# A change to a kernel

A Trainium2 kernel in Tile for eight cores. Each change is traced through the code before it is run; then its result is given, and at the end why.

## The inputs

From the reference program:

~~~python
D_MODEL = 2048
BATCH = 1
SEQ = 256
DEPTH = 1
D_FF = 5504
SSD_D_INNER = 2048
SSD_HEAD_DIM = 64
SSD_HEADS = SSD_D_INNER // SSD_HEAD_DIM
SSD_GROUPS = 4
SSD_HEADS_PER_GROUP = SSD_HEADS // SSD_GROUPS
SSD_STATE = 128
SSD_CONV = 4
SSD_CHUNK = 128
SSD_CONV_DIM = SSD_D_INNER + 2 * SSD_GROUPS * SSD_STATE
S5_WIDTH = 1024
S5_GROUP_SIZE = 16
S5_GROUPS = S5_WIDTH // S5_GROUP_SIZE
S5_STATE = 64
OFF_XBC = SSD_D_INNER
OFF_DT = OFF_XBC + SSD_CONV_DIM
OFF_U = OFF_DT + SSD_HEADS
OFF_GATES = OFF_U + S5_WIDTH
IN_COLS = OFF_GATES + 2 * D_MODEL
N_ADA = 9
EPS = 1e-6
kernel_name = "hybrid_ssd_s5_gated_macaron_block"
~~~

The reference program's inputs, by name, type and shape, before any split over the cores:

~~~text
x: bfloat16 [1, 256, 2048]
c: bfloat16 [1, 2048]
w_ada: bfloat16 [1, 2048, 18432]
b_ada: bfloat16 [1, 18432]
norm_ffn1: bfloat16 [1, 2048]
w_ffn1_in: bfloat16 [1, 2048, 11008]
w_ffn1_out: bfloat16 [1, 5504, 2048]
norm_mix: bfloat16 [1, 2048]
w_in: bfloat16 [1, 2048, 10272]
conv_w: bfloat16 [1, 4, 3072]
conv_b: bfloat16 [1, 3072]
dt_bias: bfloat16 [1, 32]
a_log: bfloat16 [1, 32]
d_ssd: bfloat16 [1, 32]
ssd_norm_w: bfloat16 [1, 2048]
w_a_proj: bfloat16 [1, 2048, 2048]
s5_lambda_re: bfloat16 [1, 64, 64]
s5_lambda_im: bfloat16 [1, 64, 64]
s5_b_re: bfloat16 [1, 64, 64, 16]
s5_b_im: bfloat16 [1, 64, 64, 16]
s5_c_re: bfloat16 [1, 64, 16, 64]
s5_c_im: bfloat16 [1, 64, 16, 64]
s5_d: bfloat16 [1, 64, 16]
s5_log_dt: bfloat16 [1, 64]
w_b_glu: bfloat16 [1, 1024, 4096]
w_out: bfloat16 [1, 2048, 2048]
norm_ffn2: bfloat16 [1, 2048]
w_ffn2_in: bfloat16 [1, 2048, 11008]
w_ffn2_out: bfloat16 [1, 5504, 2048]
norm_final: bfloat16 [2048]
~~~

## The kernel

This version passes the check below. Parts that the changes do not touch are left out, as marked.

~~~python
import math
from concourse import mybir
import concourse.bass as bass
import concourse.tile as tile
BF = mybir.dt.bfloat16
F32 = mybir.dt.float32
HF = mybir.dt.float16
I32 = mybir.dt.int32
AF = mybir.ActivationFunctionType
ALU = mybir.AluOpType
AX = ("core_a", "core_b", "hbm")
D = 2048
FF = 5504
FL = 688
FP = 704
EPS = 1e-6
OFF_XBC = 2048
OFF_DT = 5120
OFF_U = 5152
OFF_G = 6176
MAGIC = 12582912.0
TWO_PI = 6.2831850
HID_S = 1.0 / 64
SND_S = 1.0 / 16
XG_S = 1.0 / 16
DEPTH = 3
class InOrder:
    def __init__(self, tc, eng):
        self.tc, self.eng = tc, eng
    def __getattr__(self, name):
        f = getattr(self.eng, name)
        def call(*args, **kwargs):
            return self.tc.keep_in_program_order(f(*args, **kwargs))
        return call
def input_shard_spec():
    return {
        "w_ffn1_out": (None, AX, None),
        "w_ffn2_out": (None, AX, None),
        "w_a_proj": (None, None, AX),
        "w_out": (None, None, AX),
        "norm_ffn1": (None, AX),
        "norm_mix": (None, AX),
# ... lines 43 to 57 left out
def kernel(tc, ins, outs):
    nc = tc.nc
    out = outs[0]
    V, S, G, T = (InOrder(tc, e) for e in (nc.vector, nc.scalar, nc.gpsimd, nc.tensor))
    Q = InOrder(tc, nc.sync)
    pid = nc.partition_id()
    pid_g = pid // 2
    def spdma(o, i):
        return Q.dma_start(out=o, in_=i)
    big = []
    gate = [None]
    def wdma(o, i, ahead=None):
        d = Q.dma_start(out=o, in_=i)
        depth = DEPTH if ahead is None else ahead
        if len(big) >= depth:
            tc.add_manual_dep(d.ins, big[-depth].ins.name,
                              mybir.DependencyInfo(mybir.DependencyClass.Sync, mybir.DependencyReason.DATA),
                              reason="bounded queue")
        if gate[0] is not None:
            tc.add_manual_dep(d.ins, gate[0].ins.name,
                              mybir.DependencyInfo(mybir.DependencyClass.Sync, mybir.DependencyReason.DATA),
                              reason="leave the queues to an exchange")
            gate[0] = None
        big.append(d)
        return d
    with (
        tc.sbuf_pool(name="cst", bufs=1) as cst,
        tc.sbuf_pool(name="wts", bufs=1) as wts,
        tc.sbuf_pool(name="rcv", bufs=1) as rcv,
        tc.sbuf_pool(name="act", bufs=1) as act,
        tc.psum_pool(name="ps", bufs=1) as psp,
        nc.allow_non_contiguous_dma(reason="small parameter loads"),
    ):
        def tmp(shape, dt, name, tag="tmp", bufs=5):
            return act.tile(shape, dt, name=name, tag=tag, bufs=bufs)
        def small(shape, dt, name):
            return cst.tile(shape, dt, name=name)
        def acc(name, shape=(128, 512), dt=F32):
            return psp.tile(list(shape), dt, name=name, tag="acc", bufs=5)
        def msc(name, shape=(128, 512), dt=F32):
            return psp.tile(list(shape), dt, name=name, tag="msc", bufs=3)
        RS = rcv.tile([128, 8, 2, 256], HF, name="RS")
        R1 = rcv.tile([128, 8, 2, 258], HF, name="R1")
        R2 = rcv.tile([128, 8, 2, 258], HF, name="R2")
        mods1 = rcv.tile([128, 8, 4], F32, name="mods1")
        ssg = [rcv.tile([128, 8, 2], F32, name=f"ssg{i}") for i in range(4)]
        sems_n = 24
        coll = tc.collective(
            replica_groups=[list(range(8))],
            shared_outs=[RS[:], R1[:], R2[:], mods1[:]] + [t[:] for t in ssg],
            sems=sems_n,
        )
        with coll as cc:
            sem_i = [0]
            def bcast(o, i, acq=None, **pat):
                s = cc.sems[sem_i[0]]
                sem_i[0] += 1
                inc = cc.remote_dma_broadcast_einops(o, i, remote_sem=s, **pat)
                cc.wait_inc(s, 16, acquire=[o if acq is None else acq])
            ident = small([128, 128], BF, "ident")
            ones_bf = small([128, 128], BF, "ones_bf")
            V.memset(ones_bf[:], 1.0)
            G.affine_select(out=ident[:], in_=ones_bf[:], pattern=[[-1, 128]], base=0,
                            channel_multiplier=1, compare_op=ALU.is_equal, fill=0.0)
            ones_f = small([128, 128], F32, "ones_f")
            V.memset(ones_f[:], 1.0)
            ident_f = small([128, 128], F32, "ident_f")
            G.affine_select(out=ident_f[:], in_=ones_f[:], pattern=[[-1, 128]], base=0,
                            channel_multiplier=1, compare_op=ALU.is_equal, fill=0.0)
            ident_h = small([128, 128], HF, "ident_h")
            V.tensor_copy(ident_h[:], ident[:])
            mhalf = small([128, 8], F32, "mhalf")
            V.memset(mhalf[:], -0.5)
            xt = [tmp([128, 2048], BF, f"xt{i}") for i in range(2)]
            prA = small([36, 128], BF, "prA")
            spdma(prA[0:16, :], ins["c"][0].rearrange("(k p) -> k p", p=128))
            spdma(prA[34:36, :], ins["norm_ffn1"][0].rearrange("(k p) -> k p", p=128))
            wdma(xt[0][:], ins["x"][0, 0:128, :])
            wdma(xt[1][:], ins["x"][0, 128:256, :])
            bv = ins["b_ada"][0].rearrange("(m d) -> m d", d=2048)
            for h in range(2):
                spdma(prA[16 + 9 * h:25 + 9 * h, :], bv[:, bass.ds(pid * 256 + 128 * h, 128)])
            wadav = ins["w_ada"][0].rearrange("(k p) c -> p k c", p=128)
            def load_ada(m):
                ts_ = []
                for q in range(2):
                    t = wts.tile([128, 8, 256], BF, name=f"ada{m}_{q}", tag="ada", bufs=4)
                    for e in range(2):
                        wdma(t[:, 4 * e:4 * e + 4, :],
                             wadav[:, 8 * q + 4 * e:8 * q + 4 * e + 4, bass.ds(pid * 256 + 2048 * m, 256)], 4)
                    ts_.append(t)
                return ts_
            def load_ffn_in(w, nm, hook=None):
                return list(load_ffn_in_gen(w, nm, hook))
            def load_ffn_in_gen(w, nm, hook=None):
                wv = w[0].rearrange("(k p) c -> p k c", p=128)
                for q in range(4):
                    t = wts.tile([128, 4, 1440], BF, name=f"{nm}_{q}", tag="big", bufs=6)
                    for e in range(2):
                        for ab in range(2):
                            wdma(t[:, 2 * e:2 * e + 2, 752 * ab:752 * ab + FL],
                                 wv[:, 4 * q + 2 * e:4 * q + 2 * e + 2, bass.ds(pid * FL + FF * ab, FL)])
                            if hook:
                                hook()
                    yield t
            def pad_ffn_in(ts_):
                for t in ts_:
                    V.memset(t[:, :, FL:FP], 0.0)
                    V.tensor_copy(t[:, :, 704:752], t[:, :, 1392:1440])
            def load_ffn_out(w, nm):
                t = wts.tile([128, 6, 2048], BF, name=nm, tag="outw", bufs=1)
                if nm == "wo1":
                    G.memset(t[:, 5, :], 0.0)
                wv = w[0, 0:640, :].rearrange("(k p) c -> p k c", p=128)
                for q in range(5):
                    for e in range(2):
                        wdma(t[:, q, 1024 * e:1024 * e + 1024], wv[:, q, 1024 * e:1024 * e + 1024], 4)
                wdma(t[0:48, 5, :], w[0, 640:688, :])
                if nm == "wo2":
                    wdma(t[48:128, 5, :], w[0, 560:640, :])
                return t
# ... lines 179 to 185 left out
            pend = []
            def prow(key, n, src):
                rowsB[key] = cur[0]
                pend.append((prB[cur[0]:cur[0] + n, :], src))
                cur[0] += n
# ... lines 191 to 225 left out
            def hook():
                for _ in range(2):
                    nxt = next(pend_i, None)
                    if nxt is not None:
                        spdma(*nxt)
# ... lines 231 to 238 left out
            modc = small([128, 9, 2], F32, "modc")
            def ada_mod(m):
                ps = msc(f"psm{m}", (128, 2))
                for h in range(2):
                    for k in range(16):
                        T.matmul(ps[:, h:h + 1], lhsT=wada[m][k // 8][:, k % 8, 128 * h:128 * h + 128],
                                 rhs=c_act[:, k:k + 1], start=(k == 0), stop=(k == 15))
                for h in range(2):
                    V.tensor_tensor(out=modc[:, m, h:h + 1], in0=ps[:, h:h + 1],
                                    in1=colA[:, 16 + 9 * h + m:17 + 9 * h + m], op=ALU.add)
            def gain(name, norm_col, m):
                g = small([128, 2], F32, name)
                V.scalar_tensor_tensor(out=g[:], in0=modc[:, m, :], scalar=1.0, in1=norm_col,
                                       op0=ALU.add, op1=ALU.mult)
                return g
            def ffn1_in(h, w_in, hid):
                V.memset(hid[:, 5, :], 0.0)
                pss = [acc(f"pf1_{j}", (128, 2, 256)) for j in range(5)]
                def group(j, q):
                    for ab in range(2 if j < 5 else 1):
                        c0 = 752 * ab + 128 * j
                        for k in range(4 * q, 4 * q + 4):
                            T.matmul(pss[j][:, ab, :], lhsT=w_in[q][:, k % 4, c0:c0 + 128], rhs=h[:, k, :],
                                     start=(k == 0 and ab == 0), stop=(k == 15), skip_group_check=True)
# ... lines 263 to 295 left out
            def x_part(q):
                ps = acc(f"psx{q}", (128, 2, 256))
                for kk in range(2):
                    for i in range(2):
                        k = 2 * q + kk
                        T.matmul(ps[:, kk, 128 * i:128 * i + 128], lhsT=xt[i][:, 128 * k:128 * k + 128],
                                 rhs=dgx[:, i, :], start=True, stop=True)
                dst = xnT[q // 4][:, 2 * (q % 4):2 * (q % 4) + 2, :]
                if q % 2 == 0:
                    S.copy(out=dst, in_=ps[:])
                else:
                    V.tensor_copy(dst, ps[:])
# ... lines 308 to 317 left out
            h1 = act.tile([128, 16, 256], HF, name="h1", tag="h", bufs=1)
# ... lines 319 to 326 left out
            hid1 = act.tile([128, 6, 256], HF, name="hid1", tag="hid", bufs=1)
            f1 = ffn1_in(h1, wf1, hid1)
            next(f1)
            KORD = [2 * r + hf for hf in range(2) for r in range(8)]
            def ffn2_tools(R, w_in):
                pf = {}
                def part(j, ab, half):
                    if half == 0:
                        pf[j, ab] = acc(f"pf2_{j}{ab}", (128, 257))
                    c0 = 752 * ab + 128 * j
                    for r in range(8):
                        k = 2 * r + half
                        T.matmul(pf[j, ab][:], lhsT=w_in[k // 4][:, k % 4, c0:c0 + 128], rhs=R[:, r, half, 0:257],
                                 start=(half == 0 and r == 0), stop=(half == 1 and r == 7))
                return pf, part
            EARLY = [(0, 0), (0, 1), (1, 0), (1, 1), (2, 0)]
            def ffn2_in(pf, part, rs_fn, w_in):
                hid = act.tile([128, 6, 256], HF, name="hid2", tag="hid", bufs=1)
                V.memset(hid[:, 5, :], 0.0)
                for n, (j, ab) in enumerate(EARLY):
                    part(j, ab, 1)
                    if n == 0:
                        rst = rs_fn()
                for j in range(6):
                    pair = []
                    for ab in range(2 if j < 5 else 1):
                        if (j, ab) not in pf:
                            part(j, ab, 0)
                            part(j, ab, 1)
                        pair.append(pf[j, ab])
                    sa = tmp([128, 256], F32, f"sa2_{j}", tag="sa", bufs=3)
                    ta = tmp([128, 256], F32, f"ta2_{j}", tag="ta", bufs=2)
                    bi = tmp([128, 2], F32, f"bi2_{j}", tag="bi", bufs=3)
                    if j < 5:
                        pa, pb = pair[0][:, 0:256], pair[1][:, 0:256]
                        V.tensor_copy(bi[:, 0:1], pair[0][:, 256:257])
                        V.tensor_scalar(out=bi[:, 1:2], in0=pair[1][:, 256:257], scalar1=HID_S, scalar2=None, op0=ALU.mult)
                        V.tensor_tensor(out=ta[:], in0=pa, in1=rst[:], op=ALU.mult)
                        S.activation(out=sa[:], in_=ta[:], func=AF.Silu, bias=bi[:, 0:1])
                        tb = tmp([128, 256], F32, f"tb2_{j}", tag="ta", bufs=2)
                        V.scalar_tensor_tensor(out=tb[:], in0=pb, scalar=HID_S, in1=rst[:], op0=ALU.mult, op1=ALU.mult)
                        V.scalar_tensor_tensor(out=hid[:, j, :], in0=tb[:], scalar=bi[:, 1:2], in1=sa[:],
                                               op0=ALU.add, op1=ALU.mult)
                    else:
                        ps = pair[0]
                        V.tensor_copy(bi[:, 0:1], ps[:, 256:257])
                        V.tensor_tensor(out=ta[:], in0=ps[:, 0:256], in1=rst[:], op=ALU.mult)
                        V.tensor_scalar(out=ta[64:112, :], in0=ta[64:112, :], scalar1=bi[64:112, 0:1], scalar2=HID_S,
                                        op0=ALU.add, op1=ALU.mult)
                        S.activation(out=sa[64:112, :], in_=ta[0:48, :], func=AF.Silu, bias=bi[0:48, 0:1])
                        V.tensor_tensor(out=hid[0:48, j, :], in0=ta[64:112, :], in1=sa[64:112, :], op=ALU.mult)
                return hid
            def ffn_out(tag, hid, w_out, fill=None):
                for half in range(2):
                    snd = tmp([128, 8, 256], HF, f"snd{tag}{half}")
                    pos = [acc(f"po{tag}{half}{s2}", (128, 2, 256)) for s2 in range(4)]
                    def mm(s2, e, j):
                        c0 = 256 * (2 * s2 + e) + 128 * half
                        T.matmul(pos[s2][:, e, :], lhsT=w_out[:, j, c0:c0 + 128], rhs=hid[:, j, :],
                                 start=(j == 0 and e == 0), stop=(j == 5), skip_group_check=True)
                    if half == 0:
                        for j in range(5):
                            for s2 in range(4):
                                for e in range(2):
                                    mm(s2, e, j)
                    for s2 in range(4):
                        for e in range(2):
                            for j in range(5 if half == 0 else 0, 6):
                                mm(s2, e, j)
                        if s2 % 2 == 0:
                            S.activation(out=snd[:, 2 * s2:2 * s2 + 2, :], in_=pos[s2][:], func=AF.Copy, scale=SND_S / HID_S)
                        else:
                            V.tensor_scalar(out=snd[:, 2 * s2:2 * s2 + 2, :], in0=pos[s2][:], scalar1=SND_S / HID_S,
                                            scalar2=None, op0=ALU.mult)
                    bcast(RS[:, :, half, :], snd[:], rearrange="R p S f -> S p R f")
                    if fill:
                        fill(half)
                def sum_half(half):
                    ps = msc(f"pr{tag}{half}", (128, 256))
                    for r in range(8):
                        T.matmul(ps[:], lhsT=ident_h[:], rhs=RS[:, r, half, :], start=(r == 0), stop=(r == 7))
                    return ps
                return sum_half
            hg = small([128, 2], F32, "hg1")
            def fill_a():
                ada_mod(2)
                V.tensor_scalar(out=hg[:], in0=modc[:, 2, :], scalar1=0.5 / SND_S, scalar2=None, op0=ALU.mult)
            for m in (2, 4):
                wada[m] = load_ada(m)
            wo1 = load_ffn_out(ins["w_ffn1_out"], "wo1")
            wi = [wts.tile([128, 4, 1440], BF, name=f"wi_{q}", tag="big", bufs=6) for q in range(4)]
            wiv = ins["w_in"][0].rearrange("(k p) c -> p k c", p=128)
            CU, CB, CC, CX, CDT, CZ, CGA, CGB = 0, 128, 256, 384, 640, 672, 928, 1184
            segs = [
                (CU, pid * 128 + OFF_U, 128),
                (CB, pid_g * 128 + (OFF_XBC + 2048), 128),
                (CC, pid_g * 128 + (OFF_XBC + 2560), 128),
                (CDT, pid * 4 + OFF_DT, 4),
                (CX, pid * 256 + OFF_XBC, 256),
                (CZ, pid * 256, 256),
                (CGA, pid * 256 + OFF_G, 256),
                (CGB, pid * 256 + (OFF_G + 2048), 256),
            ]
            def load_wi(lo, hi):
                for dst, src, n in segs[lo:hi]:
                    for q in range(4):
                        wdma(wi[q][:, :, dst:dst + n], wiv[:, 4 * q:4 * q + 4, bass.ds(src, n)], 4)
            next(f1)
            xres = act.tile([128, 2, 256], F32, name="xres", tag="xf", bufs=2)
            psr = msc("psr", (128, 2, 256), BF)
            for h in range(2):
                for i in range(2):
                    T.transpose(psr[:, h, 128 * i:128 * i + 128], xsl[:, i, 128 * h:128 * h + 128], ident[:])
            V.tensor_copy(xres[:], psr[:])
            psB = msc("psB", (128, 50), BF)
            T.transpose(psB[:, 0:nB], prB[0:nB, :], ident[0:nB, 0:nB])
            colB = small([128, 50], F32, "colB")
            V.tensor_copy(colB[:, 0:nB], psB[:, 0:nB])
            def cB(key, n=1):
                return colB[:, rowsB[key]:rowsB[key] + n]
            s5r = tmp([4, 3, 128], F32, "s5r")
            V.tensor_copy(s5r[:, 0:2, :], s5l[:])
            V.tensor_copy(s5r[:, 2, :].rearrange("j (g p) -> j g p", g=2),
                          s5t[:].unsqueeze(2).broadcast_to([4, 2, 64]))
            dsr = small([2, 128], F32, "dsr")
            V.tensor_copy(dsr[:].rearrange("j (g p) -> j g p", g=2), dsm[:].unsqueeze(2).broadcast_to([2, 2, 64]))
            psP = msc("psP", (128, 16), F32)
            for i in range(3):
                T.transpose(psP[:, 4 * i:4 * i + 4], s5r[:, i, :], ident_f[0:4, 0:4])
            T.transpose(psP[:, 12:14], dsr[:], ident_f[0:2, 0:2])
            prm = small([128, 14], F32, "prm")
            V.tensor_copy(prm[:], psP[:, 0:14])
# ... lines 459 to 462 left out
            sdt = small([128, 4], F32, "sdt")
            S.activation(out=sdt[:], in_=prm[:, 8:12], func=AF.Exp)
            S.activation(out=aneg[:], in_=dtb[:, 1:2], func=AF.Exp)
            V.tensor_scalar(out=aneg[:], in0=aneg[:], scalar1=-1.0, scalar2=None, op0=ALU.mult)
            def s4(name):
                return small([128, 4], F32, name)
            def tt(o, a, b, op):
                V.tensor_tensor(out=o, in0=a, in1=b, op=op)
            def ts(o, a, s1, s2, o0, o1):
                V.tensor_scalar(out=o, in0=a, scalar1=s1, scalar2=s2, op0=o0, op1=o1)
            def wrap(o, a, scratch):
                ts(scratch, a, MAGIC, -MAGIC, ALU.add, ALU.add)
                tt(o, a, scratch, ALU.subtract)
            lr, li = s4("lr"), prm[:, 4:8]
            V.tensor_scalar(out=lr[:], in0=prm[:, 0:4], scalar1=-1e-4, scalar2=None, op0=ALU.min)
# ... lines 478 to 525 left out
            for q in range(2):
                for j in range(4):
                    for hf in range(2):
                        c0 = (2 * j + hf) * 16
                        V.tensor_copy(bexp[64 * hf:64 * hf + 64, q, j, c0:c0 + 16], bb[64 * hf:64 * hf + 64, q, j, :])
                cv = cexp[:, q].rearrange("p j (h s) -> p (j h) s", h=2)
                G.affine_select(out=cv, in_=cfull[:, q], pattern=[[-16, 8], [0, 64]], base=0,
                                channel_multiplier=1, compare_op=ALU.is_ge, fill=0.0)
                G.affine_select(out=cv, in_=cv, pattern=[[16, 8], [0, 64]], base=15,
                                channel_multiplier=-1, compare_op=ALU.is_ge, fill=0.0)
            next(f1)
            fill_a()
            pad_ffn_in(wf1)
            next(f1)
            ada_mod(4)
            wada[3] = load_ada(3)
            load_wi(0, 5)
            iot = tmp([128, 256], F32, "iot")
            G.iota(iot[:], pattern=[[1, 256]], base=0, channel_multiplier=0, allow_small_or_imprecise_dtypes=True)
            fr = tmp([128, 4, 256], F32, "fr")
            fs = tmp([128, 4, 256], F32, "fs")
# ... lines 547 to 550 left out
            cosT = small([128, 4, 256], BF, "cosT")
            S.activation(out=sinT[:], in_=fr[:], func=AF.Sin, scale=TWO_PI)
            V.tensor_scalar(out=fr[:], in0=fr[:], scalar1=0.25, scalar2=None, op0=ALU.add)
            wrap(fr[:], fr[:], fs[:])
            S.activation(out=cosT[:], in_=fr[:], func=AF.Sin, scale=TWO_PI)
            diag = small([128, 16, 128], BF, "diag")
            for i in range(16):
                V.tensor_scalar(out=diag[:, i, :], in0=ident[:], scalar1=colB[:, rowsB["cw0"] + i:rowsB["cw0"] + i + 1],
                                scalar2=None, op0=ALU.mult)
            maskf = small([128, 384], BF, "maskf")
            V.memset(maskf[:], 1.0)
            G.affine_select(out=maskf[:, 0:128], in_=ones_bf[:], pattern=[[1, 128]], base=0,
                            channel_multiplier=-1, compare_op=ALU.is_ge, fill=0.0)
            G.affine_select(out=maskf[:, 256:384], in_=ones_bf[:], pattern=[[1, 128]], base=0,
                            channel_multiplier=-1, compare_op=ALU.is_ge, fill=0.0)
            bT = small([128, 2, 4, 128], BF, "bT")
            cT = small([128, 2, 4, 128], BF, "cT")
            def s5_transposes():
                for q in range(2):
                    psb = msc(f"psb{q}", (128, 4, 128), BF)
                    psc = msc(f"psc{q}", (128, 4, 128), BF)
                    for j in range(4):
                        T.transpose(psb[:, j, :], bexp[:, q, j, :], ident[:])
                        T.transpose(psc[:, j, :], cexp[:, q, j, :], ident[:])
                    V.tensor_copy(bT[:, q], psb[:])
                    if q == 0:
                        V.tensor_copy(cT[:, q], psc[:])
                    else:
                        V.tensor_scalar(out=cT[:, q], in0=psc[:], scalar1=-1.0, scalar2=None, op0=ALU.mult)
            def fill1(half):
                if half == 0:
                    ada_mod(3)
            sum1 = ffn_out("1", hid1, wo1, fill1)
            def ss_cols(tag, sq):
                ps = msc(f"pss{tag}", (128, 2))
                for t in range(2):
                    for half in range(2):
                        T.matmul(ps[:, t:t + 1], lhsT=sq[:, half, 128 * t:128 * t + 128], rhs=ones_bf[:, 0:1],
                                 start=(half == 0), stop=(half == 1))
                col = small([128, 2], F32, f"ssc{tag}")
                V.tensor_copy(col[:], ps[:])
                return col
            def resid(tag, sum_half, gcol, xprev, gnext, m=None, sg=None, R=None, between=None):
                xnew = act.tile([128, 2, 256], F32, name=f"x{tag}", tag="xf", bufs=2)
                xg = act.tile([128, 2, 258], HF, name=f"xg{tag}", tag="xg", bufs=3)
                sq = act.tile([128, 2, 256], BF, name=f"sq{tag}", tag="xg", bufs=3)
                if R is not None:
                    V.tensor_copy(xg[:, :, 256:257], modc[:, m, :].unsqueeze(2))
                    V.memset(xg[:, :, 257:258], 0.0)
                for half in range(2):
                    ps = sum_half(half)
                    V.scalar_tensor_tensor(out=xnew[:, half, :], in0=ps[:], scalar=gcol[:, half:half + 1],
                                           in1=xprev[:, half, :], op0=ALU.mult, op1=ALU.add)
                    S.activation(out=xg[:, half, 0:256], in_=xnew[:, half, :], func=AF.Copy, scale=gnext[:, half:half + 1])
                    if R is not None:
                        bcast(R[:, :, half, :], xg[:, half, :], repeat="R p f -> S p R f")
                    V.tensor_tensor(out=sq[:, half, :], in0=xnew[:, half, :], in1=xnew[:, half, :], op=ALU.mult)
                    if half == 0 and between:
                        next(between)
                if R is None:
                    return xnew, xg, sq
                col = ss_cols(tag, sq)
                bcast(sg[:], col[:], repeat="R p f -> S p R f")
                next(between)
                def rs_pre():
                    rc = small([128, 2], F32, f"rc{tag}")
                    V.tensor_reduce(out=rc[:], in_=sg[:].rearrange("p r t -> p t r"), op=ALU.add,
                                    axis=mybir.AxisListType.X)
                    V.tensor_scalar(out=rc[:], in0=rc[:], scalar1=1.0 / D, scalar2=EPS, op0=ALU.mult, op1=ALU.add)
                    G.tensor_tensor(out=rc[:], in0=rc[:], in1=mhalf[:, 0:2], op=ALU.pow)
                    dg = tmp([128, 2, 128], F32, f"dg{tag}", tag="dg", bufs=1)
                    for t in range(2):
                        V.tensor_scalar(out=dg[:, t, :], in0=ident_f[:], scalar1=rc[:, t:t + 1], scalar2=1.0 / XG_S,
                                        op0=ALU.mult, op1=ALU.mult)
                    return dg
                dg = rs_pre()
                def rs_fn():
                    ps = msc(f"psn{tag}", (128, 256))
                    for t in range(2):
                        T.matmul(ps[:, 128 * t:128 * t + 128], lhsT=ones_f[:], rhs=dg[:, t, :], start=True, stop=True)
                    rst = act.tile([128, 256], F32, name=f"rst{tag}", tag="f1k", bufs=2)
                    V.tensor_copy(rst[:], ps[:])
                    return rst
                return xnew, rs_fn
            G2 = gain("G2", cB("nmix", 2), 4)
            V.tensor_scalar(out=G2[:], in0=G2[:], scalar1=XG_S, scalar2=None, op0=ALU.mult)
            PROJ = [CDT, CU, CB, CC, CX, CX + 128, CZ, CZ + 128, CGA, CGA + 128, CGB, CGB + 128]
            pj = {}
            def proj_part(c0, half):
                m = 4 if c0 == CDT else 128
                if half == 0:
                    pj[c0] = acc(f"pj{c0}", (128, 257))
                for r in range(8):
                    k = 2 * r + half
                    mm = T.matmul(pj[c0][0:m, :], lhsT=wi[k // 4][:, k % 4, c0:c0 + m], rhs=R1[:, r, half, 0:257],
                                  start=(half == 0 and r == 0), stop=(half == 1 and r == 7))
                    if c0 == CDT and half == 0 and r == 0:
                        gate[0] = mm
            def proj_first():
                s5_transposes()
                yield
                for c0 in PROJ[0:5]:
                    proj_part(c0, 0)
                yield
            x1, rs2 = resid("1", sum1, hg, xres, G2, 3, ssg[0], R1, proj_first())
            proj_part(CDT, 1)
            rst2 = [rs2()]
            proj_part(CU, 1)
            load_wi(5, 8)
            mixw = wts.tile([128, 12288], BF, name="mixw", tag="outw", bufs=1)
# ... lines 661 to 666 left out
            wo = mixw[:, 8192:12288].rearrange("p (k c) -> p k c", k=16)
            for t, nm, m in ((wa, "w_a_proj", 5), (wo, "w_out", 6)):
                tv = ins[nm][0].rearrange("(k p) c -> p k c", p=128)
                for e in range(4):
                    wdma(t[:, 4 * e:4 * e + 4, :], tv[:, 4 * e:4 * e + 4, :], 4)
                wada[m] = load_ada(m)
            def evac(c0, m=128, bscale=None):
                ps = pj[c0]
                t = tmp([128, 256], F32, f"t{c0}", tag="ta", bufs=2)
                bi = tmp([128, 2], F32, f"bi{c0}", tag="bi", bufs=3)
                if bscale is None:
                    V.tensor_copy(bi[0:m, 0:1], ps[0:m, 256:257])
                else:
                    V.tensor_scalar(out=bi[0:m, 0:1], in0=ps[0:m, 256:257], scalar1=bscale, scalar2=None, op0=ALU.mult)
                V.tensor_tensor(out=t[0:m, :], in0=ps[0:m, 0:256], in1=rst2[0][0:m, :], op=ALU.mult)
                return t, bi
            def proj(c0):
                proj_part(c0, 0)
                proj_part(c0, 1)
            mixb = act.tile([128, 4096], BF, name="mixb", tag="h", bufs=1)
# ... lines 687 to 696 left out
            BT, CT = xc[:, 0, :], xc[:, 1, :]
            def ev_pad(i, c0):
                t, bi = evac(c0)
                S.activation(out=xpad[:, i, 3:259], in_=t[:], func=AF.Identity, bias=bi[:, 0:1])
            def conv(i, dg, key):
                ps = msc(f"pcv{i}", (128, 256))
                for t in range(4):
                    T.matmul(ps[:], lhsT=diag[:, 4 * dg + t, :], rhs=xpad[:, i, t:t + 256], start=(t == 0), stop=(t == 3))
                S.activation(out=xc[:, i, :], in_=ps[:], func=AF.Silu, bias=cB(key))
            def ev_z(i):
                t, bi = evac(CZ + 128 * i)
                S.activation(out=zs[:, i, :], in_=t[:], func=AF.Silu, bias=bi[:, 0:1])
            gt = small([128, 2, 2, 256], BF, "gt")
            def ev_gate(ab, i):
                t, bi = evac((CGA, CGB)[ab] + 128 * i, bscale=0.5)
                S.activation(out=gt[:, ab, i, :], in_=t[:], func=AF.Tanh, scale=0.5, bias=bi[:, 0:1])
            def bu_part(q, jj):
                ps = msc(f"psbu{q}{jj}", (128, 2, 256))
                for e in range(2):
                    T.matmul(ps[:, e, :], lhsT=bT[:, q, 2 * jj + e, :], rhs=uT[:], start=True, stop=True)
                S.copy(out=bu[:, q, 2 * jj:2 * jj + 2, :], in_=ps[:])
            def scan(q, j):
                V.tensor_tensor_scan(out=wsc[:, q, j, :], data0=mg[:, j:j + 1].broadcast_to([128, 256]),
                                     data1=win[:, q, j, :], initial=0.0, op0=ALU.mult, op1=ALU.add)
# ... lines 721 to 729 left out
            dav = act.tile([4, 256], F32, name="dav", tag="f1k", bufs=2)
# ... lines 731 to 748 left out
            E = act.tile([128, 2, 2, 384], HF, name="E", tag="hid", bufs=1)
# ... lines 750 to 794 left out
            ysq = act.tile([128, 2, 256], BF, name="ysq", tag="xg", bufs=3)
            yv = act.tile([128, 2, 256], F32, name="yv", tag="f2k", bufs=1)
# ... lines 797 to 861 left out
            ybv = act.tile([128, 256], F32, name="ybv", tag="f1k", bufs=2)
            V.scalar_tensor_tensor(out=ybv[:], in0=uT[:], scalar=cB("s5d"), in1=psyb[:], op0=ALU.mult, op1=ALU.add)
            gb = small([128, 256], HF, "gb")
            S.activation(out=gb[:], in_=ybv[:], func=AF.Gelu_apprx_tanh)
            gbr = RS[:, :, 0, :]
            bcast(gbr, gb[:], repeat="R p f -> S p R f")
            wf2.append(next(wf2g))
            ada_mod(6)
            yn = act.tile([128, 16, 256], HF, name="yn", tag="h", bufs=1)
            for r in range(8):
                V.tensor_tensor(out=yn[:, 2 * r:2 * r + 2, :], in0=R2[:, r, :, 0:256].bitcast(BF),
                                in1=rgb[:, r // 2, :].unsqueeze(1).broadcast_to([128, 2, 256]), op=ALU.mult)
            ev_gate(1, 0)
            ev_gate(1, 1)
            m1 = act.tile([128, 2, 256], F32, name="m1", tag="f2k", bufs=1)
            for i in range(2):
                ps = acc(f"ppa{i}", (128, 256))
                for k in range(16):
                    T.matmul(ps[:], lhsT=wa[:, k, 128 * i:128 * i + 128], rhs=yn[:, k, :], start=(k == 0), stop=(k == 15))
                V.scalar_tensor_tensor(out=m1[:, i, :], in0=gt[:, 0, i, :], scalar=1.0, in1=ps[:], op0=ALU.add, op1=ALU.mult)
            qb = act.tile([128, 2, 256], F32, name="qb", tag="xf", bufs=2)
            mrg = small([128, 2, 256], HF, "mrg")
            gtb = tmp([128, 2, 256], BF, "gtb", tag="sa", bufs=3)
            V.tensor_scalar(out=gtb[:], in0=gt[:, 1], scalar1=0.5, scalar2=0.5, op0=ALU.mult, op1=ALU.add)
            for i in range(2):
                ps = {}
                for ab in (1, 0):
                    ps[ab] = acc(f"pgl{i}{ab}", (128, 256))
                    for k in range(8):
                        T.matmul(ps[ab][:], lhsT=wb[:, k, ab, 128 * i:128 * i + 128], rhs=gbr[:, k, :],
                                 start=(k == 0), stop=(k == 7))
                    if ab == 1:
                        tg = tmp([128, 256], BF, f"tg{i}", tag="sa", bufs=3)
                        S.activation(out=tg[:], in_=ps[1][:], func=AF.Tanh, scale=0.5)
                        V.scalar_tensor_tensor(out=tg[:], in0=tg[:], scalar=1.0, in1=gtb[:, i, :],
                                               op0=ALU.add, op1=ALU.mult)
                V.tensor_tensor(out=qb[:, i, :], in0=tg[:], in1=ps[0][:], op=ALU.mult)
                V.tensor_tensor(out=mrg[:, i, :], in0=qb[:, i, :], in1=m1[:, i, :], op=ALU.add)
                bcast(R1[:, :, i, 0:256], mrg[:, i, :], repeat="R p f -> S p R f")
            ada_mod(7)
            hg2 = small([128, 2], F32, "hg2")
            V.tensor_scalar(out=hg2[:], in0=modc[:, 5, :], scalar1=0.5, scalar2=None, op0=ALU.mult)
            G3 = gain("G3", cB("nf2", 2), 7)
            V.tensor_scalar(out=G3[:], in0=G3[:], scalar1=XG_S, scalar2=None, op0=ALU.mult)
            pwo = [msc(f"pwo{i}", (128, 256)) for i in range(2)]
            wo_first = []
            def wo_part(i, half):
                for r in range(8):
                    k = 2 * r + half
                    mm = T.matmul(pwo[i][:], lhsT=wo[:, k, 128 * i:128 * i + 128], rhs=R1[:, r, half, 0:256],
                                  start=(half == 0 and r == 0), stop=(half == 1 and r == 7))
                    wo_first.append(mm)
            wo_part(0, 0)
            gate[0] = wo_first[0]
            wf2 += list(wf2g)
            wo_part(1, 0)
            def sum2(i):
                wo_part(i, 1)
                return pwo[i]
            pf, part = ffn2_tools(R2, wf2)
            def ffn2_first():
                yield
                for j, ab in EARLY:
                    part(j, ab, 0)
                yield
            x2, rs3 = resid("2", sum2, hg2, x1, G3, 6, ssg[1], R2, ffn2_first())
            wo2 = load_ffn_out(ins["w_ffn2_out"], "wo2")
            wada[8] = load_ada(8)
            pad_ffn_in(wf2)
            hid2 = ffn2_in(pf, part, rs3, wf2)
            sum3 = ffn_out("2", hid2, wo2, lambda half: ada_mod(8) if half == 0 else None)
            hg3 = small([128, 2], F32, "hg3")
            V.tensor_scalar(out=hg3[:], in0=modc[:, 8, :], scalar1=0.5 / SND_S, scalar2=None, op0=ALU.mult)
            Gf = small([128, 2], F32, "Gf")
            V.tensor_scalar(out=Gf[:], in0=cB("nfin", 2), scalar1=XG_S, scalar2=None, op0=ALU.mult)
            x3, xg4, sq4 = resid("3", sum3, hg3, x2, Gf)
            fin = tmp([128, 2, 256], HF, "fin")
            psF = acc("psF", (128, 2, 256), HF)
            for t in range(2):
                for half in range(2):
                    T.transpose(psF[:, t, 128 * half:128 * half + 128], xg4[:, half, 128 * t:128 * t + 128], ident_h[:])
            S.copy(out=fin[:], in_=psF[:])
            colf = ss_cols("f", sq4)
            bcast(ssg[3][:], colf[:], repeat="R p f -> S p R f")
            bcast(R1[:, :, :, 0:256], fin[:], repeat="R p t f -> S p R t f")
            sst = small([128, 2], F32, "sst")
            V.tensor_reduce(out=sst[:], in_=ssg[3][:].rearrange("p r t -> p t r"),
                            op=ALU.add, axis=mybir.AxisListType.X)
            V.tensor_scalar(out=sst[:], in0=sst[:], scalar1=1.0 / D, scalar2=EPS, op0=ALU.mult, op1=ALU.add)
            G.tensor_tensor(out=sst[:], in0=sst[:], in1=mhalf[:, 0:2], op=ALU.pow)
            V.tensor_scalar(out=sst[:], in0=sst[:], scalar1=1.0 / XG_S, scalar2=None, op0=ALU.mult)
            for t in range(2):
                ot = tmp([128, 8, 256], BF, f"ot{t}")
                if t == 0:
                    V.tensor_scalar(out=ot[:], in0=R1[:, :, t, 0:256], scalar1=sst[:, t:t + 1], scalar2=None, op0=ALU.mult)
                else:
                    S.activation(out=ot[:], in_=R1[:, :, t, 0:256], func=AF.Copy, scale=sst[:, t:t + 1])
                spdma(out[0, 128 * t:128 * t + 128, :], ot[:].rearrange("p r f -> p (r f)"))
~~~

## The check

Each version is built for the chip and then run in the instruction-level simulator with its race detector on. The run must end, and the outputs must be finite and agree with the reference within bounds. A version can fail by a data race, a semaphore race, a deadlock, NaN or inf, wrong values, a read of memory that it has not written, or a refusal by the build. The simulator fills memory that was never written with NaN and refuses most reads of bytes that still belong to an earlier tile. Tile gives a tile its slot at its first write; tiles of one tag take their slots in the order in which the code first writes them, while other ready work may be reordered; a deadlock over slots is found when the kernel is built.

## Change 1, to the kernel above

~~~diff
--- before.py
+++ after.py
@@ -100,11 +100,12 @@
         R1 = rcv.tile([128, 8, 2, 258], HF, name="R1")
         R2 = rcv.tile([128, 8, 2, 258], HF, name="R2")
         mods1 = rcv.tile([128, 8, 4], F32, name="mods1")
-        ssg = [rcv.tile([128, 8, 2], F32, name=f"ssg{i}") for i in range(4)]
+        ssg = [rcv.tile([128, 8, 2], F32, name=f"ssg{i}") for i in range(3)]
+        rcv_ssf = [rcv.tile([128, 8, 1], F32, name=f"ssf{i}") for i in range(2)]
         sems_n = 24
         coll = tc.collective(
             replica_groups=[list(range(8))],
-            shared_outs=[RS[:], R1[:], R2[:], mods1[:]] + [t[:] for t in ssg],
+            shared_outs=[RS[:], R1[:], R2[:], mods1[:]] + [t[:] for t in ssg + rcv_ssf],
             sems=sems_n,
         )
         with coll as cc:
@@ -407,6 +408,36 @@
                         T.matmul(ps[:], lhsT=ident_h[:], rhs=RS[:, r, half, :], start=(r == 0), stop=(r == 7))
                     return ps
                 return sum_half
+            def ffn_out_tok(hid, w_out, fill):
+                for t in range(2):
+                    snd = tmp([128, 8, 2, 128], HF, f"sndk{t}")
+                    pos = [acc(f"pk{t}{s2}", (128, 2, 2, 128)) for s2 in range(4)]
+                    def mm(s2, e, j):
+                        for c in range(2):
+                            c0 = 256 * (2 * s2 + e) + 128 * c
+                            T.matmul(pos[s2][:, e, c, :], lhsT=w_out[:, j, c0:c0 + 128],
+                                     rhs=hid[:, j, 128 * t:128 * t + 128],
+                                     start=(j == 0 and e == 0 and c == 0), stop=(j == 5), skip_group_check=True)
+                    if t == 0:
+                        for j in range(5):
+                            for s2 in range(4):
+                                for e in range(2):
+                                    mm(s2, e, j)
+                    for s2 in range(4):
+                        for e in range(2):
+                            for j in range(5 if t == 0 else 0, 6):
+                                mm(s2, e, j)
+                        o = snd[:, 2 * s2:2 * s2 + 2]
+                        if t == 1 and s2 == 3:
+                            S.activation(out=o[:, 0], in_=pos[s2][:, 0], func=AF.Copy, scale=SND_S / HID_S)
+                            V.tensor_scalar(out=o[:, 1], in0=pos[s2][:, 1], scalar1=SND_S / HID_S,
+                                            scalar2=None, op0=ALU.mult)
+                        elif s2 % 2 == 0:
+                            S.activation(out=o, in_=pos[s2][:], func=AF.Copy, scale=SND_S / HID_S)
+                        else:
+                            V.tensor_scalar(out=o, in0=pos[s2][:], scalar1=SND_S / HID_S, scalar2=None, op0=ALU.mult)
+                    bcast(RS[:, :, t, :], snd[:].rearrange("p s c f -> p s (c f)"), rearrange="R p S f -> S p R f")
+                    fill(t)
             hg = small([128, 2], F32, "hg1")
             def fill_a():
                 ada_mod(2)
@@ -594,21 +625,23 @@
                 xnew = act.tile([128, 2, 256], F32, name=f"x{tag}", tag="xf", bufs=2)
                 xg = act.tile([128, 2, 258], HF, name=f"xg{tag}", tag="xg", bufs=3)
                 sq = act.tile([128, 2, 256], BF, name=f"sq{tag}", tag="xg", bufs=3)
-                if R is not None:
-                    V.tensor_copy(xg[:, :, 256:257], modc[:, m, :].unsqueeze(2))
-                    V.memset(xg[:, :, 257:258], 0.0)
+                V.tensor_copy(xg[:, :, 256:257], modc[:, m, :].unsqueeze(2))
+                V.memset(xg[:, :, 257:258], 0.0)
+                gg = small([128, 2], F32, f"gg{tag}")
+                V.tensor_tensor(out=gg[:], in0=gcol[:], in1=gnext[:], op=ALU.mult)
+                xpg = act.tile([128, 2, 256], F32, name=f"xpg{tag}", tag="f2k", bufs=1)
+                for half in range(2):
+                    S.activation(out=xpg[:, half, :], in_=xprev[:, half, :], func=AF.Copy, scale=gnext[:, half:half + 1])
                 for half in range(2):
                     ps = sum_half(half)
+                    V.scalar_tensor_tensor(out=xg[:, half, 0:256], in0=ps[:], scalar=gg[:, half:half + 1],
+                                           in1=xpg[:, half, :], op0=ALU.mult, op1=ALU.add)
+                    bcast(R[:, :, half, :], xg[:, half, :], repeat="R p f -> S p R f")
                     V.scalar_tensor_tensor(out=xnew[:, half, :], in0=ps[:], scalar=gcol[:, half:half + 1],
                                            in1=xprev[:, half, :], op0=ALU.mult, op1=ALU.add)
-                    S.activation(out=xg[:, half, 0:256], in_=xnew[:, half, :], func=AF.Copy, scale=gnext[:, half:half + 1])
-                    if R is not None:
-                        bcast(R[:, :, half, :], xg[:, half, :], repeat="R p f -> S p R f")
                     V.tensor_tensor(out=sq[:, half, :], in0=xnew[:, half, :], in1=xnew[:, half, :], op=ALU.mult)
                     if half == 0 and between:
                         next(between)
-                if R is None:
-                    return xnew, xg, sq
                 col = ss_cols(tag, sq)
                 bcast(sg[:], col[:], repeat="R p f -> S p R f")
                 next(between)
@@ -929,31 +962,71 @@
             wada[8] = load_ada(8)
             pad_ffn_in(wf2)
             hid2 = ffn2_in(pf, part, rs3, wf2)
-            sum3 = ffn_out("2", hid2, wo2, lambda half: ada_mod(8) if half == 0 else None)
             hg3 = small([128, 2], F32, "hg3")
-            V.tensor_scalar(out=hg3[:], in0=modc[:, 8, :], scalar1=0.5 / SND_S, scalar2=None, op0=ALU.mult)
             Gf = small([128, 2], F32, "Gf")
             V.tensor_scalar(out=Gf[:], in0=cB("nfin", 2), scalar1=XG_S, scalar2=None, op0=ALU.mult)
-            x3, xg4, sq4 = resid("3", sum3, hg3, x2, Gf)
-            fin = tmp([128, 2, 256], HF, "fin")
-            psF = acc("psF", (128, 2, 256), HF)
-            for t in range(2):
-                for half in range(2):
-                    T.transpose(psF[:, t, 128 * half:128 * half + 128], xg4[:, half, 128 * t:128 * t + 128], ident_h[:])
-            S.copy(out=fin[:], in_=psF[:])
-            colf = ss_cols("f", sq4)
-            bcast(ssg[3][:], colf[:], repeat="R p f -> S p R f")
-            bcast(R1[:, :, :, 0:256], fin[:], repeat="R p t f -> S p R t f")
-            sst = small([128, 2], F32, "sst")
-            V.tensor_reduce(out=sst[:], in_=ssg[3][:].rearrange("p r t -> p t r"),
-                            op=ALU.add, axis=mybir.AxisListType.X)
-            V.tensor_scalar(out=sst[:], in0=sst[:], scalar1=1.0 / D, scalar2=EPS, op0=ALU.mult, op1=ALU.add)
-            G.tensor_tensor(out=sst[:], in0=sst[:], in1=mhalf[:, 0:2], op=ALU.pow)
-            V.tensor_scalar(out=sst[:], in0=sst[:], scalar1=1.0 / XG_S, scalar2=None, op0=ALU.mult)
-            for t in range(2):
-                ot = tmp([128, 8, 256], BF, f"ot{t}")
+            dg3 = act.tile([128, 2, 128], HF, name="dg3", tag="xg", bufs=3)
+            x2p = act.tile([128, 2, 2, 128], BF, name="x2p", tag="f1k", bufs=2)
+            xs0 = tmp([128, 256], F32, "xs0", tag="ta", bufs=2)
+            x3 = act.tile([128, 2, 128], F32, name="x3", tag="f1k", bufs=2)
+            psx3 = []
+            def fill3(t):
                 if t == 0:
-                    V.tensor_scalar(out=ot[:], in0=R1[:, :, t, 0:256], scalar1=sst[:, t:t + 1], scalar2=None, op0=ALU.mult)
+                    ada_mod(8)
+                    V.tensor_scalar(out=hg3[:], in0=modc[:, 8, :], scalar1=0.5 / SND_S, scalar2=None, op0=ALU.mult)
+                    V.tensor_copy(x2p[:, 0], x2[:, :, 128:256])
+                    V.tensor_tensor(out=x2p[:, 1], in0=x2[:, :, 128:256], in1=x2p[:, 0], op=ALU.subtract)
+                    for c in range(2):
+                        V.tensor_scalar(out=dg3[:, c, :], in0=ident_f[:], scalar1=hg3[:, c:c + 1], scalar2=None, op0=ALU.mult)
                 else:
-                    S.activation(out=ot[:], in_=R1[:, :, t, 0:256], func=AF.Copy, scale=sst[:, t:t + 1])
-                spdma(out[0, 128 * t:128 * t + 128, :], ot[:].rearrange("p r f -> p (r f)"))
+                    ps = msc("psx3", (128, 2, 128))
+                    for c in range(2):
+                        for i in range(2):
+                            T.matmul(ps[:, c, :], lhsT=ident[:], rhs=x2p[:, i, c, :], start=(c == 0 and i == 0),
+                                     stop=False, skip_group_check=True)
+                    psx3.append(ps)
+            ffn_out_tok(hid2, wo2, fill3)
+            V.tensor_reduce(out=xs0[:], in_=RS[:, :, 0, :].rearrange("p r f -> p f r"), op=ALU.add,
+                            axis=mybir.AxisListType.X)
+            fins = []
+            ssf = [rcv_ssf[t] for t in range(2)]
+            ot = [tmp([128, 8, 256], BF, f"ot{t}") for t in range(2)]
+            def tail_send(t, src):
+                xg4 = act.tile([128, 2, 128], HF, name=f"xg4{t}", tag="xg", bufs=3)
+                sq4 = act.tile([128, 2, 128], BF, name=f"sq4{t}", tag="sa", bufs=3)
+                for c in range(2):
+                    S.activation(out=xg4[:, c, :], in_=src[:, c, :], func=AF.Copy, scale=Gf[:, c:c + 1])
+                V.tensor_tensor(out=sq4[:], in0=src[:], in1=src[:], op=ALU.mult)
+                pss = msc(f"pssf{t}", (128, 1))
+                for c in range(2):
+                    T.matmul(pss[:], lhsT=sq4[:, c, :], rhs=ones_bf[:, 0:1], start=(c == 0), stop=(c == 1))
+                col = small([128, 1], F32, f"colf{t}")
+                V.tensor_copy(col[:], pss[:])
+                bcast(ssf[t][:], col[:], repeat="R p f -> S p R f")
+                psF = acc(f"psF{t}", (128, 2, 128), HF)
+                fin = act.tile([128, 256], HF, name=f"fin{t}", tag="ta", bufs=2)
+                for c in range(2):
+                    T.transpose(psF[:, c, :], xg4[:, c, :], ident_h[:])
+                S.copy(out=fin[:], in_=psF[:].rearrange("p c f -> p (c f)"))
+                bcast(R1[:, :, t, 0:256], fin[:], repeat="R p f -> S p R f")
+            def tail_norm(t):
+                sst = small([128, 1], F32, f"sst{t}")
+                V.tensor_reduce(out=sst[:], in_=ssf[t][:].rearrange("p r t -> p t r"), op=ALU.add,
+                                axis=mybir.AxisListType.X)
+                V.tensor_scalar(out=sst[:], in0=sst[:], scalar1=1.0 / D, scalar2=EPS, op0=ALU.mult, op1=ALU.add)
+                G.tensor_tensor(out=sst[:], in0=sst[:], in1=mhalf[:, 0:1], op=ALU.pow)
+                V.tensor_scalar(out=sst[:], in0=sst[:], scalar1=1.0 / XG_S, scalar2=None, op0=ALU.mult)
+                S.activation(out=ot[t][:, 6:8, :], in_=R1[:, 6:8, t, 0:256], func=AF.Copy, scale=sst[:])
+                V.tensor_scalar(out=ot[t][:, 0:6, :], in0=R1[:, 0:6, t, 0:256], scalar1=sst[:], scalar2=None, op0=ALU.mult)
+                spdma(out[0, 128 * t:128 * t + 128, :], ot[t][:].rearrange("p r f -> p (r f)"))
+            for c in range(2):
+                V.scalar_tensor_tensor(out=x3[:, c, :], in0=xs0[:, 128 * c:128 * c + 128], scalar=hg3[:, c:c + 1],
+                                       in1=x2[:, c, 0:128], op0=ALU.mult, op1=ALU.add)
+            tail_send(0, x3)
+            for r in range(8):
+                for c in range(2):
+                    T.matmul(psx3[0][:, c, :], lhsT=dg3[:, c, :], rhs=RS[:, r, 1, 128 * c:128 * c + 128], start=False,
+                             stop=(r == 7), skip_group_check=True)
+            tail_send(1, psx3[0])
+            tail_norm(0)
+            tail_norm(1)
~~~

### Trace

1. Hunks in order.
 - `ssg` drops to 3 tiles and two `[128, 8, 1]` tiles `rcv_ssf` join `shared_outs`; `sems_n` stays 24.
 - `ffn_out_tok` is new: `tmp` tiles `sndk0/1`, eight `acc` tiles, RS, two bcasts.
 - `resid` gains `gg` and `xpg` (tag `f2k`), computes `xg` on V straight from PSUM, and loses its `R is None` path.
 - The tail is rewritten by token halves: `dg3` and `xg4t` (tag `xg`), `x2p` and `x3` (`f1k`), `xs0` and `fin` (`ta`), `sq4t` (`sa`), `psx3` and `pssf` (`msc`), `psF` (`acc`). There are four bcasts in place of two.

2. Shared buffers and semaphores. Does any reader of `ssg[3]` remain? Its only printed uses were in the removed tail, while `ssg[0]` and `ssg[1]` go to `resid`. The printed bcasts are 2 (RS, first FFN), 3 (`resid` 1), 1 (`gb`), 2 (`mrg`), 3 (`resid` 2), 2 (RS, last FFN) and 4 (tail), in all 17. The left-out lines may hold at most 7 more, with `mods1`, `ssg[2]` and R2 halves the evident candidates. The change adds two. Their exact number is left out; nothing printed exceeds 24. Each bcast takes a fresh semaphore, so no wait can be filled by another's increment.

3. `ffn_out_tok`, accumulation flags. In t=0 the order is j, s2, e, c. The first matmul into bank s2 is j=0, e=0, c=0 with start, and the other three 128-column pieces of j=0 find clear bits and overwrite. The middle j=3 accumulates, and j=5 arrives in the second loop. In t=1, s2=3, the order is e=0: j=0..5, then e=1: j=0..5; start occurs only at e=0, j=0, c=0, so e=1, j=0 overwrites cleared columns. Each tile is 2·2·128·4 = 2048 B, one bank. The Trainium skill's PSUM page gives just this first-flag-only idiom for disjoint columns. The sums are right.

4. Slots of that function. Five `acc` slots serve pk00..pk03, then pk10 to pk13, each released by its evacuation. For t=1, s2=3, S reads `pos[3][:, 0]` and V reads `pos[3][:, 1]` in one bank. Could they collide? Tile's dependency tracking serialises two engines on one bank of a tensor, so no.

5. RS layout. `snd` is `[p, s, c, f]`, flattened to `(c f)`, so RS[:, r, t, 128c+f] is feature half c, token 128t+f. `xs0` reduces r for t=0, and `x3[:, c, :]` takes columns 128c onwards against `x2[:, c, 0:128]`. That agrees. Could a peer still be reading RS half 0 as `gbr`? The peer's `mrg` follows its `gbr` matmuls, and every core waits for all `mrg`, then R2, before sending `sndk0`. RS half 1 was last read by `sum1`, earlier still. For R1, the peer's `wo` reads precede its xg2 and RS sends, on which the tail send depends.

6. `resid`. `gg` = gcol·gnext and `xpg` = xprev·gnext give xg = ps·gg + xpg, equal algebraically to the old xnew·gnext. Who holds `f2k` (one slot)? The printed order is xpg1, yv, m1, xpg2. xpg1 is last read by half 1 of `resid` 1. m1 is last read by `mrg` i=1, before `resid` 2. Sizes are all 2048 B. Both remaining calls pass R, so the lost `None` path has no caller. `modc[:, 3]` and `[:, 6]` are written by earlier `ada_mod` calls. The PSUM operand there is single. Closed.

7. Tail slots.
 - `xg` (3): xg1, sq1, ysq, xg2, sq2, dg3, xg40, xg41. dg3 takes ysq's slot, and the last two take those of xg2 and sq2, whose readers are finished. No cycle.
 - `f1k` (2): ybv, rst2, x2p, x3. x2p is 1024 B, and x3 follows rst2's last read in `ffn2_in`.
 - `ta` (2): xs0, fin0, fin1; fin1 needs xs0 released, which occurs at the x3 writes.
 - `tmp` (5): sndk0, sndk1, ot0, ot1, each 4096 B.
 - `msc` (3): psx3 stays live while pssf0 uses another.
 The space growth is a few small tiles, so no sum is needed.

8. `psx3`. The start flag is only at c=0, i=0; c=1, i=0 overwrites cleared columns, i=1 adds the low BF part, and r=0..7 add dg3·RS. Does a different tile clear the bits in between? The tile owns its bank until `tail_send(1)` is through. `hg3` is written in `fill3(0)` after `ada_mod(8)`, before dg3 and x3. The value equals x3 for tokens 128..255, up to fp16 rounding of hg3.

9. `tail_send(0, x3)`. The source is SBUF F32. `xg4` goes through two HF transposes into `psF0` (unit step, even runs), then `fin` `[token, 256]`. `pss` contracts p over both c, giving one sum per token. `ssf[0]` is `[128, 8, 1]` and its reduce yields `[128, 1]`. Shapes agree.

10. `tail_send(1, psx3[0])`. Here `src` is a PSUM tile. `S.activation(... in_=src[:, c, :])` has one PSUM input, legal. Next is `V.tensor_tensor(out=sq4[:], in0=src[:], in1=src[:], op=ALU.mult)`. Both tensor inputs are now PSUM. Is that allowed? The Trainium skill's PSUM page says a VectorE instruction may take at most one tensor input from PSUM, and that with two the chip reads the second as zeros without an error. Nothing exempts the case where both name the same bytes; the listed exceptions are pointer scalars and MATCH_VALUE_LOAD pairs. The old `sq` line squared `xnew` in SBUF, and each other printed two-tensor V line has at most one PSUM operand. This line violates the operand rule on every schedule.

11. What follows from step 10. If the build enforces the rule, it refuses the kernel. If not, and the simulator follows the chip, `sq4` is zero for t=1 and `sst` becomes EPS^-0.5 = 1000, times 1/XG_S. Tokens 128..255 would then be grossly wrong but finite. If the simulator models neither, the product is correct. Which one applies is not shown by the code.

12. `tail_norm`. S writes `ot[t][:, 6:8]` and V writes `0:6`, disjoint and both before `spdma`. `mhalf[:, 0:1]` is written at the start, and the POOL op touches SBUF only. Closed.

13. Weighing. Layout, slots, accumulation bits and exchanges close. The sole fault is the double PSUM read in `tail_send(1, ...)`, certain on every schedule. It is an operand the hardware rules disallow, met first at build, with wrong values as the runner-up and a lenient toolchain the remaining way to pass. The forecast is a refusal by the build.

Verdict before the run: the build refuses it (chance of passing: 27 in 100).

### Result

The version was refused by the build.

~~~text
AssertionError: tensor_tensor: in0 and in1 cannot both be in PSUM; an instruction reads at most one non-scalar input from PSUM (copy one to SBUF first)
~~~

## Why change 1 failed

Another version passed the same check. Against the failing version:

~~~diff
--- before.py
+++ after.py
@@ -994,9 +994,9 @@
             def tail_send(t, src):
                 xg4 = act.tile([128, 2, 128], HF, name=f"xg4{t}", tag="xg", bufs=3)
                 sq4 = act.tile([128, 2, 128], BF, name=f"sq4{t}", tag="sa", bufs=3)
+                S.activation(out=sq4[:], in_=src[:], func=AF.Square)
                 for c in range(2):
-                    S.activation(out=xg4[:, c, :], in_=src[:, c, :], func=AF.Copy, scale=Gf[:, c:c + 1])
-                V.tensor_tensor(out=sq4[:], in0=src[:], in1=src[:], op=ALU.mult)
+                    V.tensor_scalar(out=xg4[:, c, :], in0=src[:, c, :], scalar1=Gf[:, c:c + 1], scalar2=None, op0=ALU.mult)
                 pss = msc(f"pssf{t}", (128, 1))
                 for c in range(2):
                     T.matmul(pss[:], lhsT=sq4[:, c, :], rhs=ones_bf[:, 0:1], start=(c == 0), stop=(c == 1))
~~~

The second call, `tail_send(1, psx3[0])`, passes a PSUM tile as `src`: `psx3` gets `ps = msc("psx3", (128, 2, 128))`, and `msc` allocates from `psp`, the PSUM pool. Inside `tail_send`, `V.tensor_tensor(out=sq4[:], in0=src[:], in1=src[:], op=ALU.mult)` then has both tensor inputs in PSUM. The first call, `tail_send(0, x3)`, gives the same line an SBUF tile from `act`, so there it is legal; only the call with t = 1 trips the assertion.

The rule is in the message: an instruction "reads at most one non-scalar input from PSUM". The Trainium skill's PSUM page states the same limit for VectorE.

The repair's `S.activation(out=sq4[:], in_=src[:], func=AF.Square)` removes the fault: squaring takes one tensor input. This cures it, since no instruction with two PSUM tensor inputs remains there. The line that forms `xg4` moves to V as `V.tensor_scalar`, with one PSUM tensor and a per-partition scalar from SBUF; that move exchanges engines and is not needed for the cure.

In the kernel before the change the square read `xnew[:, half, :]` twice, an SBUF tile, and that protected it.

On a chip. The build refuses this version, so no program exists and nothing reaches a chip.

The trace in hindsight. The forecast was right. Step 10 decided it: it followed `src` to `psx3[0]` and set both operands against the one-PSUM-input rule. In step 7 the order "xg1, sq1, ysq, xg2, sq2, dg3, xg40, xg41" is sound as printed, but "dg3 takes ysq's slot" also supposes that no left-out line between `ysq` and `resid` 2 uses the tag; from `resid` 2 on nothing is left out. Step 8 names only the rounding of `hg3`: the low part of `x2` is rounded too, to BF in `x2p[:, 1]`. Step 2 rested on left-out lines for the semaphore total; its printed count, 2+3+1+2+3+2+4 = 17, holds. The result settles the doubt in step 11: the builder does enforce the limit. It settles nothing about the slots, flags and buffers closed in the other steps, though the passing version keeps those lines.

To carry over. When a helper is called with a PSUM tile in one call and an SBUF tile in another, check each VectorE line in it that reads the argument as both tensor inputs.
